# A change to a kernel

A Trainium2 kernel in Tile for eight cores. Each change is traced through the code before it is run; then its result is given, and at the end why.

## The inputs

From the reference program:

~~~python
D_MODEL = 1024
BATCH = 1
SEQ = 1024
DEPTH = 1
PLE_DIM = 256
EPS = 1e-6
NEG = -1e30
GDN_HEADS = 4
GDN_DK = 128
GDN_DV = 128
GDN_CONV = 4
GDN_CHUNK = 64
NSA_HEADS = 8
NSA_GROUPS = 2
NSA_HPG = NSA_HEADS // NSA_GROUPS
NSA_DK = 64
NSA_DV = 64
CMP_LEN = 32
CMP_STRIDE = 16
CMP_HIDDEN = 256
SEL_BLOCK = 64
SEL_TOPN = 16
SEL_QCHUNK = 64
WINDOW = 512
WIN_QBLOCK = 128
FORCED_SCORE = 1e9
D_FF = 2816
FFN_CONV = 3
IN_SPLITS = (
    GDN_HEADS * GDN_DK,
    GDN_HEADS * GDN_DK,
    GDN_HEADS * GDN_DV,
    GDN_HEADS * GDN_DV,
    GDN_HEADS,
    GDN_HEADS,
    NSA_HEADS * NSA_DK,
    NSA_GROUPS * NSA_DK,
    NSA_GROUPS * NSA_DV,
    NSA_GROUPS * NSA_DK,
    NSA_GROUPS * NSA_DV,
    NSA_GROUPS * NSA_DK,
    NSA_GROUPS * NSA_DV,
    NSA_HEADS * 3,
    2 * D_MODEL,
)
D_IN = sum(IN_SPLITS)
kernel_name = 'hybrid_gdn_nsa_convffn_layer'
~~~

The reference program's inputs, by name, type and shape, before any split over the cores:

~~~text
x: bfloat16 [1, 1024, 1024]
p: bfloat16 [1, 1, 1024, 256]
norm_mix_pre: bfloat16 [1, 1024]
w_in: bfloat16 [1, 1024, 5408]
conv_qkv: bfloat16 [1, 4, 1536]
a_log: bfloat16 [1, 4]
dt_bias: bfloat16 [1, 4]
gdn_norm: bfloat16 [1, 128]
cmp_pos_k: bfloat16 [1, 32, 64]
cmp_w1_k: bfloat16 [1, 2048, 256]
cmp_w2_k: bfloat16 [1, 256, 64]
cmp_pos_v: bfloat16 [1, 32, 64]
cmp_w1_v: bfloat16 [1, 2048, 256]
cmp_w2_v: bfloat16 [1, 256, 64]
w_a2d: bfloat16 [1, 512, 1024]
w_b2d: bfloat16 [1, 512, 1024]
w_o: bfloat16 [1, 1024, 1024]
norm_mix_post: bfloat16 [1, 1024]
norm_ffn_pre: bfloat16 [1, 1024]
w_up: bfloat16 [1, 1024, 5632]
conv_ffn: bfloat16 [1, 3, 5632]
conv_ffn_b: bfloat16 [1, 5632]
w_down: bfloat16 [1, 2816, 1024]
norm_ffn_post: bfloat16 [1, 1024]
w_ple: bfloat16 [1, 256, 1024]
w_ple_gate: bfloat16 [1, 1024, 1024]
norm_ple_post: bfloat16 [1, 1024]
~~~

## The kernel

This version passes the check below. Parts that the changes do not touch are left out, as marked.

~~~python
import numpy as np
import ml_dtypes
from concourse import mybir
import concourse.bass as bass
F32 = mybir.dt.float32
BF = mybir.dt.bfloat16
A = mybir.ActivationFunctionType
OP = mybir.AluOpType
AX = mybir.AxisListType.X
NEG = -1e30
EPS = 1e-6
O_QA, O_KA, O_VA, O_ZA, O_BA, O_AA, O_QB = 0, 512, 1024, 1536, 2048, 2052, 2056
O_KCM, O_VCM, O_KSL, O_VSL, O_KWI, O_VWI, O_GN, O_GM = 2568, 2696, 2824, 2952, 3080, 3208, 3336, 3360
DBG = None
def input_shard_spec():
    return {}
def _consts():
    bf = ml_dtypes.bfloat16
    p = np.arange(128)[:, None]
    f = np.arange(128)[None, :]
    parts = {}
    parts["ident"] = (p == f).astype(np.float32)
# ... lines 23 to 66 left out
def kernel(tc, ins, outs):
    nc = tc.nc
    V, S, G, T, SY = nc.vector, nc.scalar, nc.gpsimd, nc.tensor, nc.sync
# ... lines 70 to 75 left out
    gh = pid // 2
    half = pid % 2
    quart = (pid % 4) // 2
    blk = half * 4 + gh
    ds = bass.ds
    def dbg(name, ap):
        if DBG is not None:
            DBG(nc, name, ap)
    import contextlib
    seg_es = [contextlib.ExitStack()]
    def seg(set_name):
        seg_es[0].close()
        seg_es[0] = contextlib.ExitStack()
        ld = S.preload_act_table_set(set_name)
        tc.keep_in_program_order(ld)
        seg_es[0].enter_context(tc.issue_after(ld.ins))
    SET_LE, SET_SILU, SET_GELU, SET_TANH = "natural_log_exp_and_others", "silu_and_others", "gelu_apprx_tanh_and_others", "exp_and_others"
    x = ins["x"][0]
    w_in = ins["w_in"][0]
    es = contextlib.ExitStack()
    es.enter_context(tc.block(schedule_with_timeline_sim=True))
    cst = es.enter_context(tc.sbuf_pool(name="cst", bufs=1))
    wp = es.enter_context(tc.sbuf_pool(name="wp", bufs=6))
    keep = es.enter_context(tc.sbuf_pool(name="keep", bufs=1))
    def wchunk(shape, pool=None):
        pool = pool or wp
        return pool.tile(shape, BF, tag="wc", name="wc")
    CB = cst.tile([128, cb.shape[1]], BF, name="CB")
    idt = cst.tile([128, 128], BF, name="idt")
    CF = cst.tile([128, 256], F32, name="CF")
    def C(k):
        o, n = off[k]
        return CB[:, o:o + n]
    ident = idt[:]
    def bc(ap, shape):
        return ap.to_broadcast(shape)
    rows1 = cst.tile([128, 128], BF, name="rows1")
    V.memset(rows1[:], 0.0)
    ones_b = cst.tile([128, 128], BF, name="ones_b")
    V.memset(ones_b[:], 1.0)
    epsb = cst.tile([128, 4], F32, name="epsb")
# ... lines 117 to 121 left out
    pv = cst.tile([128, 128], F32, name="pv")
    cw0 = cst.tile([128, 88], F32, name="cw0")
    cw1 = cst.tile([128, 88], F32, name="cw1")
    zm = cst.tile([128, 9], F32, name="zm")
    V.memset(zm[:], 1.0)
    V.memset(zm[:, 0:1], 0.0)
    mhalf = cst.tile([128, 1], F32, name="mhalf")
    V.memset(mhalf[:], -0.5)
    hmask = cst.tile([128, 1], F32, name="hmask")
    V.tensor_copy(hmask[:], zm[:, ds(pid, 1)])
    hfm = cst.tile([128, 1], F32, name="hfm")
    V.tensor_copy(hfm[:], zm[:, ds(half, 1)])
    YAs = keep.tile([128, 10, 130], BF, name="YAs")
    YBs = keep.tile([64, 8, 130], BF, name="YBs")
    YAr = keep.tile([128, 8, 130], BF, name="YAr")
    YA = keep.tile([128, 4, 130], BF, name="YA")
    YB = keep.tile([128, 4, 130], BF, name="YB")
    gT = keep.tile([128, 16, 130], BF, name="gT")
    xres = keep.tile([128, 8, 130], BF, name="xres")
    pT = keep.tile([128, 2, 128], BF, name="pT")
# ... lines 142 to 144 left out
    sb = pa.enter_context(tc.sbuf_pool(name="sb", bufs=1))
    ps = pa.enter_context(tc.psum_pool(name="ps", bufs=2))
    def pbank(tag, shape=None, dt=F32, bufs=None):
        return ps.tile(shape or [128, 512], dt, tag=tag, bufs=bufs, name="ps_" + tag)
    def pj(shape=None, dt=F32):
        return pbank("pj", shape, dt, 2)
    def pg(shape=None, dt=F32):
        return pbank("pg", shape, dt, 3)
    def pn(shape=None, dt=F32):
        return pbank("pn", shape, dt, 3)
    def b2(name, shape=None):
        return sb.tile(shape or [128, 1024], BF, tag="b2", bufs=6, name=name)
    def g1(name, shape=None, tag="rot", bufs=3):
        return sb.tile(shape or [128, 4, 128], BF, tag=tag, bufs=bufs, name=name)
    def g2(name):
        return g1(name, tag=name, bufs=1)
    seg(SET_LE)
    SY.dma_start(out=idt[:], in_=cb_d[:, 0:128])
    xts = []
    for t in range(4):
        xt = b2("xt")
        SY.dma_start(out=xt[:], in_=x[ds(half * 512 + t * 128, 128), :])
        xts.append(xt)
    xh4 = sb.tile([4, 1024], BF, name="xh4")
    S.dma_start(out=xh4[:], in_=x[ds((half * 512 + 1020) % 1024, 4), :])
    for r, nm in enumerate(["norm_mix_pre", "norm_mix_post", "norm_ffn_pre", "norm_ffn_post", "norm_ple_post"]):
        S.dma_start(out=rows1[8 * r:8 * r + 8, :], in_=ins[nm][0].rearrange("(k p) -> k p", p=128))
    cq = ins["conv_qkv"][0]
    for i, o in ((0, 0), (1, 512), (2, 1024)):
        S.dma_start(out=rows1[40 + 4 * i:44 + 4 * i, :], in_=cq[:, ds(gh * 128 + o, 128)])
    S.dma_start(out=rows1[52:53, :], in_=ins["gdn_norm"][:, :])
    wv = w_in.rearrange("(k p) n -> p k n", p=128)
    wch = wi.tile([128, 8, 4, 128], BF, name="wch")
    wn = wi.tile([128, 8, 512], BF, name="wn")
    wtn = wi.tile([128, 8, 140], BF, name="wtn")
    wba = wi.tile([128, 8, 2], BF, name="wba")
    xT = wi.tile([128, 8, 516], BF, name="xT")
    xTn = wi.tile([128, 8, 256], BF, name="xTn")
    def wload(eng, dst, start, n):
        eng.dma_start(out=dst, in_=wv[:, :, ds(start, n)])
    wload(SY, wch[:, :, 0, :], gh * 128 + O_KA, 128)
    wload(SY, wch[:, :, 1, :], gh * 128 + O_QA, 128)
    wload(SY, wba[:, :, 0:1], gh + O_BA, 1)
    wload(SY, wba[:, :, 1:2], gh + O_AA, 1)
    wload(SY, wch[:, :, 2, :], gh * 128 + O_VA, 128)
    wload(SY, wn[:, :, 0:256], grp * 256 + O_QB, 256)
    wload(SY, wn[:, :, 256:320], grp * 64 + O_KSL, 64)
    wload(SY, wn[:, :, 320:384], grp * 64 + O_KWI, 64)
    wload(SY, wn[:, :, 384:448], grp * 64 + O_KCM, 64)
    wload(SY, wn[:, :, 448:512], grp * 64 + O_VCM, 64)
    wload(SY, wtn[:, :, 0:64], grp * 64 + O_VSL, 64)
    wload(SY, wtn[:, :, 64:128], grp * 64 + O_VWI, 64)
    wload(SY, wtn[:, :, 128:140], grp * 12 + O_GN, 12)
    adt = sb.tile([128, 2], BF, name="adt")
    SY.dma_start(out=adt[:, 0:1], in_=ins["a_log"][0:1, ds(gh, 1)].partition_broadcast(128).rearrange("p a b -> p (a b)"))
    SY.dma_start(out=adt[:, 1:2], in_=ins["dt_bias"][0:1, ds(gh, 1)].partition_broadcast(128).rearrange("p a b -> p (a b)"))
    wload(SY, wch[:, :, 3, :], gh * 128 + O_ZA, 128)
    SY.dma_start(out=CF[:], in_=cf_d[:, :])
    SY.dma_start(out=CB[:, 128:], in_=cb_d[:, 128:])
    QA = sb.tile([68, 1024], BF, name="QA")
    KS = sb.tile([68, 1024], BF, name="KS")
    KW = sb.tile([68, 1024], BF, name="KW")
    KC = sb.tile([68, 64], BF, name="KC")
    V.memset(KC[:], 0.0)
    av = aug_d[ds(pid, 1), :, :].rearrange("a r n -> (a r) n")
    SY.dma_start(out=QA[64:68, :], in_=av[:, 0:1024])
    SY.dma_start(out=KS[64:68, :], in_=av[:, 1024:2048])
    SY.dma_start(out=KW[64:68, :], in_=av[:, 1024:2048])
    SY.dma_start(out=KC[64:68, :], in_=av[:, 2048:2112])
    posr = sb.tile([32, 128], BF, name="posr")
    SY.dma_start(out=posr[:, 0:64], in_=ins["cmp_pos_k"][0])
    SY.dma_start(out=posr[:, 64:128], in_=ins["cmp_pos_v"][0])
    w2 = sb.tile([128, 2, 2, 64], BF, name="w2")
    SY.dma_start(out=w2[:, 0, :, :], in_=ins["cmp_w2_k"][0].rearrange("(h p) d -> p h d", p=128))
    SY.dma_start(out=w2[:, 1, :, :], in_=ins["cmp_w2_v"][0].rearrange("(h p) d -> p h d", p=128))
    gmw = []
    w1c = []
    for c in range(4):
        if c == 2:
            for q in range(2):
                wt = wchunk([128, 16, 256])
                for r, nm in enumerate(("cmp_w1_k", "cmp_w1_v")):
                    SY.dma_start(out=wt[64 * r:64 * r + 64], in_=ins[nm][0].rearrange("(q p d) h -> q d p h", d=64, q=2)[q])
                w1c.append(wt)
        wt = wchunk([128, 8, 512])
        SY.dma_start(out=wt[:], in_=wv[:, :, O_GM + 512 * c:O_GM + 512 * c + 512])
        gmw.append(wt)
    xown = sb.tile([128, 1024], BF, name="xown")
    xhal = sb.tile([16, 128], BF, name="xhal")
    SY.dma_start(out=xown[:], in_=x[ds(blk * 128, 128), :])
    SY.dma_start(out=xhal[:], in_=x[ds((blk * 128 + 1022) % 1024, 2), :].rearrange("r (k p) -> (r k) p", p=128))
    pown = sb.tile([128, 256], BF, name="pown")
    SY.dma_start(out=pown[:], in_=ins["p"][0, 0][ds(blk * 128, 128), :])
    crow0 = sb.tile([88, 128], BF, name="crow0")
    crow1 = sb.tile([88, 128], BF, name="crow1")
    cfr = ins["conv_ffn"][0]
    for r in range(2):
        SY.dma_start(out=crow0[44 * r:44 * r + 44, :], in_=cfr[r].rearrange("(i p) -> i p", p=128))
    SY.dma_start(out=crow1[0:44, :], in_=cfr[2].rearrange("(i p) -> i p", p=128))
    SY.dma_start(out=crow1[44:88, :], in_=ins["conv_ffn_b"][0].rearrange("(i p) -> i p", p=128))
    wab = []
    wt = wchunk([128, 4, 1024])
    SY.dma_start(out=wt[:], in_=ins["w_a2d"][0].rearrange("(k p) n -> p k n", p=128))
    wab.append(wt)
    wt = wchunk([128, 4, 1024])
    src = ins["w_b2d"][0].rearrange("(r i1 i0) n -> r i0 i1 n", r=8, i1=4)
    for r in range(8):
        SY.dma_start(out=wt[16 * r:16 * r + 16, :, :], in_=src[r])
    wab.append(wt)
    wo = []
    wo_v = ins["w_o"][0].rearrange("(k p) n -> p k n", p=128)
    for c in range(2):
        wt = wchunk([128, 8, 512])
        SY.dma_start(out=wt[:], in_=wo_v[:, :, 512 * c:512 * c + 512])
        wo.append(wt)
    pt = pg([128, 128], BF)
    T.transpose(pt[:], rows1[:], ident)
    V.tensor_copy(pv[:], pt[:])
    NW = lambda r, k: pv[:, 8 * r + k:8 * r + k + 1]
    ssx = sb.tile([128, 5], F32, name="ssx")
    rx = sb.tile([128, 5], F32, name="rx")
    def xnorm(t, xt, n):
        junk = b2("junk")
        S.activation(junk[0:n], xt[:], A.Square, accum_out=ssx[0:n, t:t + 1])
        S.activation(rx[0:n, t:t + 1], ssx[0:n, t:t + 1], A.Ln, scale=1.0 / 1024, bias=epsb[0:n, 0:1])
        S.activation(rx[0:n, t:t + 1], rx[0:n, t:t + 1], A.Exp, scale=-0.5)
        xs = b2("xs")
        V.tensor_scalar(xs[0:n], xt[:], rx[0:n, t:t + 1], None, op0=OP.mult)
        pt = pj([128, 8, 128], BF)
        for k in range(8):
            T.transpose(pt[:, k, 0:n], xs[0:n, 128 * k:128 * k + 128], ident[0:n, 0:n])
        return pt
    nw0 = bc(pv[:, 0:8].unsqueeze(2), [128, 8, 128])
    for t in range(4):
        pt = xnorm(t, xts[t], 128)
        V.tensor_tensor(xT[:, :, 4 + 128 * t:132 + 128 * t], pt[:], nw0, op=OP.mult)
        if t == 0:
            pt = xnorm(4, xh4, 4)
            V.scalar_tensor_tensor(xT[:, :, 0:4], pt[:, :, 0:4], hfm[:], nw0[:, :, 0:4], op0=OP.mult, op1=OP.mult)
    V.tensor_copy(xTn[:], xT[:, :, ds(quart * 256 + 4, 256)])
    def proj(i):
        p = pj()
        for k in range(8):
            T.matmul(p[:], lhsT=wch[:, k, i, :], rhs=xT[:, k, 4:516], start=(k == 0), stop=(k == 7))
        return p
    dg = sb.tile([128, 3, 4, 128], BF, name="dg")
    for i in range(3):
        for c in range(4):
            col = 40 + [4, 0, 8][i] + c
            V.tensor_scalar(dg[:, i, c, :], ident, pv[:, col:col + 1], None, op0=OP.mult)
    def gproj(i):
        raw = sb.tile([128, 515], BF, tag="raw", bufs=2, name="raw")
        sil = g1("sil", [128, 512], "sil", 3)
        ph_ = pg([128, 4])
        for k in range(8):
            T.matmul(ph_[:, 0:3], lhsT=wch[:, k, i, :], rhs=xT[:, k, 1:4], start=(k == 0), stop=(k == 7))
        V.tensor_copy(raw[:, 0:3], ph_[:, 0:3])
        p = proj(i)
        V.tensor_copy(raw[:, 3:515], p[:])
        q = pg()
        for c in range(4):
            T.matmul(q[:], lhsT=dg[:, i, c, :], rhs=raw[:, c:c + 512], start=(c == 0), stop=(c == 3))
        S.activation(sil[:], q[:], A.Silu)
        return sil
    seg(SET_SILU)
    kT = gproj(0)
    VS = sb.tile([128, 8, 65], BF, name="VS")
    VW = sb.tile([128, 8, 65], BF, name="VW")
    G.memset(VS[:, :, 64:65], 1.0)
    G.memset(VW[:, :, 64:65], 1.0)
    ba = sb.tile([128, 4, 2], F32, name="ba")
    gtr = sb.tile([128, 8, 3], F32, name="gtr")
    pba = pj([128, 4, 2])
    for t in range(4):
        for k in range(8):
            T.matmul(pba[:, t, :], lhsT=xT[:, k, 4 + 128 * t:132 + 128 * t], rhs=wba[:, k, :], start=(k == 0), stop=(k == 7))
    V.tensor_copy(ba[:], pba[:])
    qT = gproj(1)
    vT = gproj(2)
    EX = sb.tile([128, 792], BF, name="EX")
    QX = sb.tile([64, 8, 256], BF, name="QX")
    EXr = wi.tile([128, 8, 792], BF, name="EXr")
    QR = wi.tile([64, 8, 256], BF, name="QR")
    for m in (2, 3, 0, 1):
# ... lines 329 to 331 left out
        if m >= 2:
            V.tensor_copy(EX[:, 256 * m - 512:256 * m - 256], p[:])
        else:
            for j in range(2):
                V.tensor_scalar(QX[:, 2 * m + j, :], p[64 * j:64 * j + 64, :], 0.125, None, op0=OP.mult)
    V.tensor_copy(QX[:, 4:8, :], QX[:, 0:4, :])
    p = pj([128, 2, 140])
    for t in range(2):
        for k in range(8):
            T.matmul(p[:, t, :], lhsT=xTn[:, k, 128 * t:128 * t + 128], rhs=wtn[:, k, :], start=(k == 0), stop=(k == 7))
    V.tensor_copy(EX[:, 512:768].rearrange("p (t f) -> p t f", t=2), p[:, :, 0:128])
    V.tensor_copy(EX[:, 768:792].rearrange("p (t f) -> p t f", t=2), p[:, :, 128:140])
    ALL = [list(range(8))]
    with tc.collective(replica_groups=ALL, shared_outs=[EXr[:], QR[:]], sems=2, stream="kv") as cc:
        r0, r1 = cc.sems
        i0 = cc.remote_dma_broadcast_einops(EXr[:], EX[:], remote_sem=r0, repeat="R p f -> S p R f")
        i1 = cc.remote_dma_broadcast_einops(QR[:], QX[:], remote_sem=r1, rearrange="R p S f -> S p R f")
        cc.wait_inc(r0, i0, acquire=[EXr[:]])
        cc.wait_inc(r1, i1, acquire=[QR[:]])
    sz = g1("sz", [128, 512], "sz", 1)
    p = proj(3)
    S.activation(sz[:], p[:], A.Silu)
    seg(SET_LE)
    NCH = 4
    sc = lambda n, k=NCH: sb.tile([128, k], F32, name=n)
    z2 = sb.tile([128, 2, NCH], F32, name="z2")
# ... lines 358 to 361 left out
    zr = sb.tile([128, 2, NCH], F32, name="zr")
    V.tensor_scalar(zr[:], z2[:], 0.0, None, op0=OP.max)
    za = sb.tile([128, 2, NCH], F32, name="za")
    V.scalar_tensor_tensor(za[:], z2[:], -1.0, z2[:], op0=OP.mult, op1=OP.min)
# ... lines 366 to 375 left out
    gc = sb.tile([128, 2, NCH], F32, name="gc")
    V.tensor_copy(gc[:], pgc[:])
    ssq = pg([128, 2, NCH])
    for i, src in ((0, kT), (1, qT)):
# ... lines 380 to 383 left out
    lr = sb.tile([128, 2, NCH], F32, name="lr")
    S.activation(lr[:], ssq[:], A.Ln, bias=eps1)
    q3 = sb.tile([128, 3, NCH], F32, name="q3")
# ... lines 387 to 393 left out
    sp = sb.tile([128, 3, 3, NCH], BF, name="sp")
    rem = sb.tile([128, 3, NCH], F32, name="rem")
# ... lines 396 to 403 left out
    rws = sb.tile([12, 3, 128], BF, name="rws")
    V.tensor_copy(rws[:], prow[:])
    ex = sb.tile([128, 4, NCH], F32, name="ex")
# ... lines 407 to 414 left out
    def decay(row, mask):
        e = pg([128, 4, 128])
        for n in range(4):
            T.matmul(e[:, n, :], lhsT=rws[:, 0, :], rhs=sel[:, n, :], start=True, stop=False)
            T.matmul(e[:, n, :], lhsT=sel[:, n, :], rhs=rws[:, row, :], start=False, stop=False)
            T.matmul(e[:, n, :], lhsT=ident, rhs=C(mask), start=False, stop=True)
        E = g1("E")
        S.activation(E[:], e[:], A.Exp)
        return E
# ... lines 424 to 429 left out
    TT = [None, None]
    TM = [None, None]
    identb = bc(ident.unsqueeze(1), [128, 2, 128])
    identb4 = bc(ident.unsqueeze(1), [128, 4, 128])
    hs = lambda tag: sb.tile([128, 2, 128], BF, tag=tag, name=tag, bufs=2)
    for l in range(7):
        m = g1("MT")
        (V if l < 2 else G).tensor_tensor(m[:], LT[:], mask4("m%d" % l), op=OP.mult)
        for b in range(2):
            y = pg([128, 2, 128])
            for n in range(2):
                T.matmul(y[:, n, :], lhsT=m[:, 2 * b + n, :], rhs=(ident if l == 0 else TM[b][:, n, :]), start=True, stop=True)
            yn = hs("yn%d" % b)
            V.tensor_tensor(yn[:], identb, y[:], op=OP.subtract)
            tt = hs("tt%d" % b)
            if l == 0:
                V.tensor_tensor(tt[:], identb, m[:, 2 * b:2 * b + 2, :], op=OP.subtract)
                TT[b], TM[b] = tt, yn
                continue
            if l < 6:
                ptm = pg([128, 2, 128])
                for n in range(2):
                    T.matmul(ptm[:, n, :], lhsT=TT[b][:, n, :], rhs=yn[:, n, :], start=True, stop=True)
                tm = hs("tm%d" % b)
                S.copy(tm[:], ptm[:])
                TM[b] = tm
            ptt = pg([128, 2, 128])
            for n in range(2):
                T.matmul(ptt[:, n, :], lhsT=yn[:, n, :], rhs=TT[b][:, n, :], start=True, stop=True)
            if b == 0:
                S.copy(tt[:], ptt[:])
            else:
                V.tensor_copy(tt[:], ptt[:])
            TT[b] = tt
    TTn = lambda n: TT[n // 2][:, n % 2, :]
    Wp, KTl, Vp = g2("Wp"), g2("KTl"), g2("Vp")
    pk = pg([128, 4, 128], BF)
    for n in range(4):
        T.transpose(pk[:, n, :], kT[:, 128 * n:128 * n + 128], ident)
    V.tensor_tensor(Wp[:], pk[:], bc(ex[:, 1, :].unsqueeze(2), [128, 4, 128]), op=OP.mult)
    V.tensor_tensor(KTl[:], pk[:], bc(ex[:, 2, :].unsqueeze(2), [128, 4, 128]), op=OP.mult)
    pk = pg([128, 4, 128], BF)
    for n in range(4):
        T.transpose(pk[:, n, :], vT[:, 128 * n:128 * n + 128], ident)
    V.tensor_tensor(Vp[:], pk[:], bc(ex[:, 0, :].unsqueeze(2), [128, 4, 128]), op=OP.mult)
    E2 = decay(2, "LT")
    kq = pg([128, 4, 128])
    for n in range(4):
        T.matmul(kq[:, n, :], lhsT=kT[:, 128 * n:128 * n + 128], rhs=qT[:, 128 * n:128 * n + 128], start=True, stop=True)
    V.tensor_tensor(QKT[:], kq[:], E2[:], op=OP.mult)
    e3 = pg([128, 4, 128])
    for n in range(4):
        T.matmul(e3[:, n, :], lhsT=sel[:, n, :], rhs=rws[:, 2, :], start=True, stop=True)
# ... lines 483 to 502 left out
    def scan(S0b, S0f, n_steps, tag):
        Sb = [S0b]
        f = S0f
        for n in range(n_steps):
# ... lines 507 to 511 left out
            nb_ = sb.tile([128, 128], BF, name="Sb%s%d" % (tag, n))
# ... lines 513 to 517 left out
            if n < n_steps - 1:
                nf = sb.tile([128, 128], F32, tag="Sf", bufs=2, name="Sf")
# ... lines 520 to 531 left out
    S0f = sb.tile([128, 128], F32, name="S0f")
    S0b = sb.tile([128, 128], BF, name="S0b")
# ... lines 534 to 537 left out
    U = g1("U")
    oT = g1("oT", [128, 512])
    osq = g1("osq", [128, 512])
    G.memset(YAs[:], 0.0)
    G.memset(YBs[:, 0, 0:2], 0.0)
    pu = pg([128, 4, 128])
    for n in range(4):
        T.matmul(pu[:, n, :], lhsT=WcT[:, n, :], rhs=Sb[n], start=True, stop=True)
    V.tensor_tensor(U[:], U0[:], pu[:], op=OP.subtract)
    po = pg([128, 4, 128])
    for n in range(4):
        T.matmul(po[:, n, :], lhsT=Sb[n], rhs=qd[:, n, :], start=True, stop=False)
        T.matmul(po[:, n, :], lhsT=U[:, n, :], rhs=QKT[:, n, :], start=False, stop=True)
    pof = po[:].rearrange("p a b -> p (a b)")
    S.activation(osq[:], pof, A.Square)
    pss = pg([128, 512])
    T.matmul(pss[:], lhsT=ones_b[:], rhs=osq[:], start=True, stop=True)
    rg = sb.tile([128, 512], F32, name="rg")
    S.activation(rg[:], pss[:], A.Ln, scale=1.0 / 128, bias=eps1)
    S.activation(rg[:], rg[:], A.Exp, scale=-0.5)
    V.scalar_tensor_tensor(oT[:], pof, pv[:, 52:53], sz[:], op0=OP.mult, op1=OP.mult)
    yat = g1("yat")
    V.tensor_tensor(yat[:], oT[:].rearrange("p (s f) -> p s f", s=4), rg[:].rearrange("p (s f) -> p s f", s=4), op=OP.mult)
    yav = YAs[:].rearrange("p (b two) f -> p b two f", two=2)
    V.tensor_copy(yav[:, 0:4, ds(half, 1), 2:130].rearrange("p b o f -> p b (o f)"), yat[:])
    V.tensor_copy(yav[:, 1:4, ds(half, 1), 0:2].rearrange("p b o f -> p b (o f)"), yat[:, 0:3, 126:128])
    V.tensor_copy(YAs[:, ds(half * 7 + 1, 1), 0:2], yat[:, 3:4, 126:128])
    dbg("YAs", YAs[:])
    gsl = ds(grp * 4, 4)
    v2 = lambda ap: ap.rearrange("p (a b f) -> p a b f", a=2, b=2)
    w2_ = lambda ap: ap.rearrange("p (b a) f -> p a b f", a=2)
    V.tensor_copy(v2(KS[0:64, :]), w2_(EXr[0:64, gsl, 0:256]))
    V.tensor_copy(v2(QA[0:64, :]), w2_(QR[:, gsl, :]))
    V.tensor_copy(v2(KW[0:64, :]), w2_(EXr[64:128, gsl, 0:256]))
    for br, VV in ((0, VS), (1, VW)):
        for a in range(2):
            V.tensor_copy(VV[:, 4 * a:4 * a + 4, 0:64].rearrange("p (b c) f -> p b c f", b=2),
                          EXr[:, ds(grp * 4 + a, 2, step=2), 512:768].rearrange("p b (c f) -> p b c f", c=2)[:, :, :, 64 * br:64 * br + 64])
    gt12 = sb.tile([128, 8, 12], F32, name="gt12")
    for a in range(2):
# ... lines 578 to 580 left out
    mp = sb.tile([128, 3, 8, 2], F32, name="mp")
    V.memset(mp[:], -3e38)
    for i in range(8):
        for br, K in ((1, KS), (2, KW)):
            k0 = 0 if br == 1 else max(0, i - 4)
            tiles = list(range(k0, i + 1))
            for s0 in range(0, len(tiles), 4):
                ts = tiles[s0:s0 + 4]
                p = pn()
                w = 128 * len(ts)
                masks = [(ts.index(i), "GT")] if i in ts else []
                if br == 2 and i - 4 in ts:
                    masks.append((ts.index(i - 4), "LE"))
                T.matmul(p[:, 0:w], lhsT=QA[:, 128 * i:128 * i + 128], rhs=K[:, 128 * ts[0]:128 * ts[0] + w], start=True, stop=not masks)
                for mi, (o, m) in enumerate(masks):
                    T.matmul(p[:, 128 * o:128 * o + 128], lhsT=ident, rhs=C(m), start=False, stop=mi == len(masks) - 1)
                V.reduce_max(mp[:, br, i, s0 // 4:s0 // 4 + 1], p[:, 0:w], axis=AX)
    posT = sb.tile([128, 32], F32, name="posT")
    pp = pn([128, 32], BF)
    T.transpose(pp[:], posr[:], ident[0:32, 0:32])
    V.tensor_copy(posT[:], pp[:])
    X1 = b2("X1", [128, 64, 16])
    X2 = b2("X2", [128, 64, 16])
    for X, po_ in ((X1, 0), (X2, 16)):
        for a in range(2):
            V.tensor_tensor(X[:, 32 * a:32 * a + 32, :].rearrange("p (b n) c -> p b n c", b=2),
                            EXr[:, ds(grp * 4 + a, 2, step=2), 256:512].rearrange("p b (n c) -> p b n c", c=16),
                            bc(posT[:, po_:po_ + 16].unsqueeze(1).unsqueeze(1), [128, 2, 16, 16]), op=OP.add)
    phs = [pn([128, 2, 64]) for _ in range(2)]
    for s in range(2):
        pr = slice(64 * s, 64 * s + 64)
        for hd in range(2):
            for c in range(32):
                rhs = X1[pr, 0:63, c] if c < 16 else X2[pr, 1:64, c - 16]
                T.matmul(phs[s][:, hd, 0:63], lhsT=w1c[c // 16][pr, c % 16, 128 * hd:128 * hd + 128], rhs=rhs, start=(c == 0), stop=(c == 31))
    hid = sb.tile([128, 4, 64], BF, name="hid")
    GC = 2.0 * 0.7978845608028654
    hx = sb.tile([128, 4, 64], F32, tag="tmp", name="hx", bufs=2)
    hu = sb.tile([128, 4, 64], F32, tag="tmp", name="hu", bufs=2)
    for s in range(2):
        sl = slice(2 * s, 2 * s + 2)
        V.tensor_copy(hx[:, sl, 0:63], phs[s][:, :, 0:63])
        V.tensor_tensor(hu[:, sl, 0:63], hx[:, sl, 0:63], hx[:, sl, 0:63], op=OP.mult)
# ... lines 624 to 629 left out
    VC = sb.tile([64, 65], BF, name="VC")
# ... lines 631 to 640 left out
    gt = sb.tile([128, 8, 3], F32, name="gt")
# ... lines 642 to 644 left out
    p = pn()
    T.matmul(p[:], lhsT=ident, rhs=C("mc"), start=True, stop=False)
    for i in range(8):
        T.matmul(p[:, 64 * i:64 * i + 64], lhsT=QA[:, 128 * i:128 * i + 128], rhs=KC[:], start=False, stop=(i == 7))
    V.reduce_max(mp[:, 0, :, 0], p[:].rearrange("p (i n) -> p i n", n=64), axis=AX)
    nm = sb.tile([128, 3, 8], BF, name="nm")
    mm = sb.tile([128, 3, 8], F32, name="mm")
    V.tensor_tensor(mm[:], mp[:, :, :, 0], mp[:, :, :, 1], op=OP.max)
    V.tensor_scalar(nm[:], mm[:], -1e29, -1.0, op0=OP.max, op1=OP.mult)
    acc = sb.tile([128, 8, 64], F32, name="acc")
    yb = sb.tile([128, 8, 64], BF, name="yb")
    den = sb.tile([128, 3, 8], F32, name="den")
    for g_ in range(2):
        for br in (1, 2, 0):
            K = (KC, KS, KW)[br]
            dm = sb.tile([128, 4, 128], BF, tag="dm", name="dm", bufs=2)
            V.tensor_tensor(dm[:], identb4, bc(nm[:, br, 4 * g_:4 * g_ + 4].unsqueeze(2), [128, 4, 128]), op=OP.mult)
            dmf = dm[:].rearrange("p a b -> p (a b)")
            PTs = {}
            if br == 0:
                p = pn([64, 512])
                T.matmul(p[:], lhsT=K[:], rhs=QA[:, 512 * g_:512 * g_ + 512], start=True, stop=False)
                T.matmul(p[:], lhsT=ident[0:64, 0:64], rhs=C("mct")[0:64, 512 * g_:512 * g_ + 512], start=False, stop=False)
                T.matmul(p[:], lhsT=ones_b[:, 0:64], rhs=dmf, start=False, stop=True)
                P = sb.tile([64, 512], BF, tag="PT", name="PC", bufs=8)
                S.activation(P[:], p[:], A.Exp)
                PTs[0] = (P, 4 * g_, 4 * g_ + 3)
            else:
                for kt in range(0, 4 * g_ + 4):
                    lo = max(kt, 4 * g_)
                    hi = 4 * g_ + 3 if br == 1 else min(4 * g_ + 3, kt + 4)
                    if hi < lo:
                        continue
# ... lines 678 to 686 left out
                    P = sb.tile([128, 512], BF, tag="PT", name="PT", bufs=8)
# ... lines 688 to 703 left out
            else:
                tmp = sb.tile([128, 4, 64], F32, tag="tmp", name="tmp", bufs=2)
# ... lines 706 to 710 left out
        pt = pn([64, 4, 128], BF)
        for qi in range(4):
            T.transpose(pt[:, qi, :], yb[:, 4 * g_ + qi, :], ident)
        ybv = YBs[:].rearrange("p (b two) f -> p b two f", two=2)
        V.tensor_copy(ybv[:, :, g_, 2:130], pt[:])
        G.tensor_copy(ybv[:, 1:4, g_, 0:2], ybv[:, 0:3, g_, 128:130])
    G.tensor_copy(ybv[:, 0, 1, 0:2], ybv[:, 3, 0, 128:130])
    dbg("YBs", YBs[:])
    xTo = sb.tile([128, 8, 130], BF, name="xTo")
    G.tensor_copy(xTo[:], xT[:, :, ds(gh * 128 + 2, 130)])
    for c0 in range(0, 16, 3):
        n = min(3, 16 - c0)
        p = pj([128, 3, 130])
        for ci in range(n):
            c = c0 + ci
            for k in range(8):
                T.matmul(p[:, ci, :], lhsT=gmw[c // 4][:, k, 128 * (c % 4):128 * (c % 4) + 128], rhs=xTo[:, k, :], start=(k == 0), stop=(k == 7))
        V.tensor_copy(gT[:, c0:c0 + n, :], p[:, 0:n, :])
    pt = pj([128, 8, 128], BF)
    for k in range(8):
        T.transpose(pt[:, k, :], xown[:, 128 * k:128 * k + 128], ident)
    V.tensor_copy(xres[:, :, 2:130], pt[:])
    pt = pj([128, 2, 8], BF)
    T.transpose(pt[:].rearrange("p r k -> p (r k)"), xhal[:], ident[0:16, 0:16])
    V.tensor_scalar(xres[:, :, 0:2], pt[:].rearrange("p r k -> p k r"), hmask[:], None, op0=OP.mult)
    pt = pj([128, 2, 128], BF)
    for k in range(2):
        T.transpose(pt[:, k, :], pown[:, 128 * k:128 * k + 128], ident)
    V.tensor_copy(pT[:], pt[:])
    for cr, cw in ((crow0, cw0), (crow1, cw1)):
        pt = pj([128, 88], BF)
        T.transpose(pt[:], cr[:], ident[0:88, 0:88])
        V.tensor_copy(cw[:], pt[:])
    seg(SET_TANH)
    S.activation(gT[:], gT[:], A.Tanh, scale=0.5)
    seg(SET_LE)
    with tc.collective(replica_groups=ALL, shared_outs=[YAr[:]], sems=1, stream="ya") as cc:
# ... lines 748 to 762 left out
    nq = [0]
    def wchunk2(shape):
        i = nq[0]
        nq[0] += 1
        return wchunk(shape, wp if i < 2 else wq if i < 8 else wz if i < 9 else wp if i < 15 else wq)
# ... lines 768 to 770 left out
        wt = wchunk2([128, 8, 2, 256])
# ... lines 772 to 778 left out
        wt = wchunk2([128, 4, 1024])
        SY.dma_start(out=wt[:, 0:n, :], in_=wdv[:, 4 * c:4 * c + n, :])
# ... lines 781 to 784 left out
        wt = wchunk2([128, 8, 512])
        SY.dma_start(out=wt[:], in_=wpgv[:, :, 512 * c:512 * c + 512])
        wpg.append(wt)
    wpl = wchunk2([128, 2, 1024])
    SY.dma_start(out=wpl[:], in_=ins["w_ple"][0].rearrange("(k p) n -> p k n", p=128))
    w3r = pb.tile([128, 1024], BF, name="w3r")
    w4r = pb.tile([128, 1024], BF, name="w4r")
    for wr, nm in ((w3r, "norm_ffn_post"), (w4r, "norm_ple_post")):
        SY.dma_start(out=wr[:], in_=ins[nm][0:1, :].partition_broadcast(128).rearrange("p a b -> p (a b)"))
    mx = pb.tile([128, 8, 130], BF, name="mx")
    groups = ((0, 3), (3, 3), (6, 2))
    bank = lambda tag, shape, n: psb.tile(shape, F32, tag=tag, bufs=n, name="psb_" + tag)
    for c0, n in groups:
        res = []
        for Y, w, go in ((YA, wab[0], 0), (YB, wab[1], 8)):
# ... lines 800 to 803 left out
            m = pb.tile([128, 3, 130], F32, tag="mxt", name="mxt", bufs=4)
# ... lines 805 to 808 left out
    def sumsq_rsqrt(sq, ncol, scale, bias2, name):
        p = bank("mm", [128, ncol], 3)
        for k in range(8):
            T.matmul(p[:], lhsT=ones_b[:], rhs=sq[:, k, :], start=(k == 0), stop=(k == 7))
        r = pb.tile([128, ncol], F32, name="r_" + name)
        S.activation(r[:], p[:], A.Ln, scale=scale, bias=eps1)
        if bias2 is None:
            S.activation(r[:], r[:], A.Exp, scale=-0.5)
        else:
            S.activation(r[:], r[:], A.Exp, scale=-0.5, bias=bias2)
        return r
    sq = pb.tile([128, 8, 130], BF, tag="sq", name="sq", bufs=2)
    mo = []
    for c0, n in groups:
# ... lines 823 to 830 left out
    h1 = pb.tile([128, 8, 130], F32, name="h1")
    sq2 = pb.tile([128, 8, 130], BF, tag="sq", name="sq2", bufs=2)
    tmo = pb.tile([128, 8, 130], F32, tag="tmo", name="tmo")
    for (c0, n), p in zip(groups, mo):
# ... lines 835 to 839 left out
    hn = pb.tile([128, 8, 130], BF, name="hn")
# ... lines 841 to 844 left out
    ff = pb.tile([128, 22, 128], BF, name="ff")
    h1b = pb.tile([128, 8, 130], BF, tag="sq", name="h1b", bufs=2)
    G.tensor_copy(h1b[:, :, 0:128], h1[:, :, 2:130])
    h1t = pb.tile([128, 1024], BF, name="h1t")
    ptb = lambda: psb.tile([128, 8, 128], BF, tag="mm", bufs=3, name="ptb")
    pd = [bank("dn%d" % j, [128, 512], 1) for j in range(2)]
    for i in range(22):
        halves = []
        for gi in range(2):
# ... lines 854 to 857 left out
            t0 = pb.tile([128, 128], F32, tag="t0", name="t0", bufs=4)
            S.activation(t0[:], p[:, 2:130], A.Identity, scale=cw1[:, ch:ch + 1], bias=cw1[:, 44 + ch:45 + ch])
            t1 = pb.tile([128, 128], F32, tag="t1", name="t1", bufs=4)
            V.scalar_tensor_tensor(t1[:], p[:, 1:129], cw0[:, 44 + ch:45 + ch], t0[:], op0=OP.mult, op1=OP.add)
            t2 = pb.tile([128, 128], F32 if gi == 0 else BF, tag="t2%d" % gi, name="t2", bufs=4)
            V.scalar_tensor_tensor(t2[:], p[:, 0:128], cw0[:, ch:ch + 1], t1[:], op0=OP.mult, op1=OP.add)
            halves.append(t2)
        ge = pb.tile([128, 128], BF, tag="ge", name="ge", bufs=4)
# ... lines 866 to 880 left out
    jk = pb.tile([128, 8, 130], BF, tag="sq", name="jk", bufs=2)[:].rearrange("p a b -> p (a b)")
    ss = pb.tile([128, 4], F32, name="ss")
    rr = pb.tile([128, 4], F32, name="rr")
    def rsq(c, eps):
        G.tensor_tensor(rr[:, 3:4], ss[:, 0:1], ss[:, 1:2], op=OP.add)
        G.tensor_scalar(rr[:, 2:3], rr[:, 3:4], 1.0 / 1024, eps, op0=OP.mult, op1=OP.add)
        G.tensor_tensor(rr[:, c:c + 1], rr[:, 2:3], mhalf[:], op=OP.pow)
        return rr[:, c:c + 1]
    pw = pb.tile([128, 1024], F32, tag="pw", name="pw")
# ... lines 890 to 893 left out
    h2b = pb.tile([128, 1024], BF, name="h2b")
    h2 = pb.tile([128, 1024], F32, name="h2")
    h2T = pb.tile([128, 8, 128], BF, name="h2T")
    for j in range(2):
        V.scalar_tensor_tensor(h2b[:, hs_[j]], pw[:, hs_[j]], r3, h1t[:, hs_[j]], op0=OP.mult, op1=OP.add)
    pt = ptb()
# ... lines 900 to 909 left out
    e = pb.tile([128, 8, 130], F32, tag="tmo", name="e")[:].rearrange("p a b -> p (a b)")
    th = pb.tile([128, 1024], F32, tag="pw", name="th")
    ot = pb.tile([128, 1024], BF, name="ot")
# ... lines 913 to 920 left out
    every = pb.tile([128, 8, 1024], BF, name="every")
# ... lines 922 to 928 left out
        (SY, S)[t].dma_start(out=ov[:, :, t, :], in_=ev[:, :, t, :])
# ... lines 930 to 932 left out
~~~

## The check

Each version is built for the chip and then run in the instruction-level simulator with its race detector on. The run must end, and the outputs must be finite and agree with the reference within bounds. A version can fail by a data race, a semaphore race, a deadlock, NaN or inf, wrong values, a read of memory that it has not written, or a refusal by the build. The simulator fills memory that was never written with NaN and refuses most reads of bytes that still belong to an earlier tile. Tile gives a tile its slot at its first write; tiles of one tag take their slots in the order in which the code first writes them, while other ready work may be reordered; a deadlock over slots is found when the kernel is built.

## Change 1, to the kernel above

~~~diff
--- before.py
+++ after.py
@@ -109,7 +109,9 @@
     ident = idt[:]
     def bc(ap, shape):
         return ap.to_broadcast(shape)
-    rows1 = cst.tile([128, 128], BF, name="rows1")
+    rows0 = cst.tile([32, 128], BF, name="rows0")
+    rows1 = cst.tile([64, 128], BF, name="rows1")
+    V.memset(rows0[:], 0.0)
     V.memset(rows1[:], 0.0)
     ones_b = cst.tile([128, 128], BF, name="ones_b")
     V.memset(ones_b[:], 1.0)
@@ -153,26 +155,25 @@
     def pn(shape=None, dt=F32):
         return pbank("pn", shape, dt, 3)
     def b2(name, shape=None):
-        return sb.tile(shape or [128, 1024], BF, tag="b2", bufs=6, name=name)
+        return sb.tile(shape or [128, 1024], BF, tag="b2", bufs=4, name=name)
     def g1(name, shape=None, tag="rot", bufs=3):
         return sb.tile(shape or [128, 4, 128], BF, tag=tag, bufs=bufs, name=name)
     def g2(name):
         return g1(name, tag=name, bufs=1)
     seg(SET_LE)
+    xh4 = sb.tile([4, 1024], BF, name="xh4")
+    SY.dma_start(out=xh4[:], in_=x[ds((half * 512 + 1020) % 1024, 4), :])
     SY.dma_start(out=idt[:], in_=cb_d[:, 0:128])
+    row8 = lambda nm: ins[nm][0].rearrange("(k p) -> k p", p=128)
+    S.dma_start(out=rows0[0:8, :], in_=row8("norm_mix_pre"))
+    cq = ins["conv_qkv"][0]
+    for i, o in ((0, 0), (1, 512), (2, 1024)):
+        S.dma_start(out=rows0[8 + 4 * i:12 + 4 * i, :], in_=cq[:, ds(gh * 128 + o, 128)])
     xts = []
     for t in range(4):
-        xt = b2("xt")
+        xt = sb.tile([128, 1024], BF, tag="b2", bufs=4, name="xt")
         SY.dma_start(out=xt[:], in_=x[ds(half * 512 + t * 128, 128), :])
         xts.append(xt)
-    xh4 = sb.tile([4, 1024], BF, name="xh4")
-    S.dma_start(out=xh4[:], in_=x[ds((half * 512 + 1020) % 1024, 4), :])
-    for r, nm in enumerate(["norm_mix_pre", "norm_mix_post", "norm_ffn_pre", "norm_ffn_post", "norm_ple_post"]):
-        S.dma_start(out=rows1[8 * r:8 * r + 8, :], in_=ins[nm][0].rearrange("(k p) -> k p", p=128))
-    cq = ins["conv_qkv"][0]
-    for i, o in ((0, 0), (1, 512), (2, 1024)):
-        S.dma_start(out=rows1[40 + 4 * i:44 + 4 * i, :], in_=cq[:, ds(gh * 128 + o, 128)])
-    S.dma_start(out=rows1[52:53, :], in_=ins["gdn_norm"][:, :])
     wv = w_in.rearrange("(k p) n -> p k n", p=128)
     wch = wi.tile([128, 8, 4, 128], BF, name="wch")
     wn = wi.tile([128, 8, 512], BF, name="wn")
@@ -187,6 +188,7 @@
     wload(SY, wba[:, :, 0:1], gh + O_BA, 1)
     wload(SY, wba[:, :, 1:2], gh + O_AA, 1)
     wload(SY, wch[:, :, 2, :], gh * 128 + O_VA, 128)
+    wload(SY, wch[:, :, 3, :], gh * 128 + O_ZA, 128)
     wload(SY, wn[:, :, 0:256], grp * 256 + O_QB, 256)
     wload(SY, wn[:, :, 256:320], grp * 64 + O_KSL, 64)
     wload(SY, wn[:, :, 320:384], grp * 64 + O_KWI, 64)
@@ -195,10 +197,12 @@
     wload(SY, wtn[:, :, 0:64], grp * 64 + O_VSL, 64)
     wload(SY, wtn[:, :, 64:128], grp * 64 + O_VWI, 64)
     wload(SY, wtn[:, :, 128:140], grp * 12 + O_GN, 12)
+    for r, nm in enumerate(["norm_mix_post", "norm_ffn_pre"]):
+        SY.dma_start(out=rows1[8 * r:8 * r + 8, :], in_=row8(nm))
+    SY.dma_start(out=rows1[32:33, :], in_=ins["gdn_norm"][:, :])
     adt = sb.tile([128, 2], BF, name="adt")
     SY.dma_start(out=adt[:, 0:1], in_=ins["a_log"][0:1, ds(gh, 1)].partition_broadcast(128).rearrange("p a b -> p (a b)"))
     SY.dma_start(out=adt[:, 1:2], in_=ins["dt_bias"][0:1, ds(gh, 1)].partition_broadcast(128).rearrange("p a b -> p (a b)"))
-    wload(SY, wch[:, :, 3, :], gh * 128 + O_ZA, 128)
     SY.dma_start(out=CF[:], in_=cf_d[:, :])
     SY.dma_start(out=CB[:, 128:], in_=cb_d[:, 128:])
     QA = sb.tile([68, 1024], BF, name="QA")
@@ -217,21 +221,22 @@
     w2 = sb.tile([128, 2, 2, 64], BF, name="w2")
     SY.dma_start(out=w2[:, 0, :, :], in_=ins["cmp_w2_k"][0].rearrange("(h p) d -> p h d", p=128))
     SY.dma_start(out=w2[:, 1, :, :], in_=ins["cmp_w2_v"][0].rearrange("(h p) d -> p h d", p=128))
+    EX = sb.tile([128, 792], BF, name="EX")
     gmw = []
     w1c = []
     for c in range(4):
         if c == 2:
             for q in range(2):
                 wt = wchunk([128, 16, 256])
+                if q == 0:
+                    G.tensor_copy(wt[0:1, 0, 0:1], EX[0:1, 0:1])
                 for r, nm in enumerate(("cmp_w1_k", "cmp_w1_v")):
                     SY.dma_start(out=wt[64 * r:64 * r + 64], in_=ins[nm][0].rearrange("(q p d) h -> q d p h", d=64, q=2)[q])
                 w1c.append(wt)
         wt = wchunk([128, 8, 512])
         SY.dma_start(out=wt[:], in_=wv[:, :, O_GM + 512 * c:O_GM + 512 * c + 512])
         gmw.append(wt)
-    xown = sb.tile([128, 1024], BF, name="xown")
     xhal = sb.tile([16, 128], BF, name="xhal")
-    SY.dma_start(out=xown[:], in_=x[ds(blk * 128, 128), :])
     SY.dma_start(out=xhal[:], in_=x[ds((blk * 128 + 1022) % 1024, 2), :].rearrange("r (k p) -> (r k) p", p=128))
     pown = sb.tile([128, 256], BF, name="pown")
     SY.dma_start(out=pown[:], in_=ins["p"][0, 0][ds(blk * 128, 128), :])
@@ -257,30 +262,31 @@
         wt = wchunk([128, 8, 512])
         SY.dma_start(out=wt[:], in_=wo_v[:, :, 512 * c:512 * c + 512])
         wo.append(wt)
-    pt = pg([128, 128], BF)
-    T.transpose(pt[:], rows1[:], ident)
-    V.tensor_copy(pv[:], pt[:])
+    pt = pg([128, 32], BF)
+    T.transpose(pt[:], rows0[:], ident[0:32, 0:32])
+    V.tensor_copy(pv[:, 64:96], pt[:])
     NW = lambda r, k: pv[:, 8 * r + k:8 * r + k + 1]
     ssx = sb.tile([128, 5], F32, name="ssx")
     rx = sb.tile([128, 5], F32, name="rx")
     def xnorm(t, xt, n):
-        junk = b2("junk")
+        junk = sb.tile([128, 1024], BF, tag="junk", bufs=1, name="junk")
         S.activation(junk[0:n], xt[:], A.Square, accum_out=ssx[0:n, t:t + 1])
         S.activation(rx[0:n, t:t + 1], ssx[0:n, t:t + 1], A.Ln, scale=1.0 / 1024, bias=epsb[0:n, 0:1])
         S.activation(rx[0:n, t:t + 1], rx[0:n, t:t + 1], A.Exp, scale=-0.5)
-        xs = b2("xs")
+        xs = sb.tile([128, 1024], BF, tag="xs", bufs=2, name="xs")
         V.tensor_scalar(xs[0:n], xt[:], rx[0:n, t:t + 1], None, op0=OP.mult)
         pt = pj([128, 8, 128], BF)
         for k in range(8):
             T.transpose(pt[:, k, 0:n], xs[0:n, 128 * k:128 * k + 128], ident[0:n, 0:n])
         return pt
-    nw0 = bc(pv[:, 0:8].unsqueeze(2), [128, 8, 128])
+    nw0 = bc(pv[:, 64:72].unsqueeze(2), [128, 8, 128])
+    pt = xnorm(4, xh4, 4)
+    V.scalar_tensor_tensor(xT[:, :, 0:4], pt[:, :, 0:4], hfm[:], nw0[:, :, 0:4], op0=OP.mult, op1=OP.mult)
     for t in range(4):
         pt = xnorm(t, xts[t], 128)
         V.tensor_tensor(xT[:, :, 4 + 128 * t:132 + 128 * t], pt[:], nw0, op=OP.mult)
-        if t == 0:
-            pt = xnorm(4, xh4, 4)
-            V.scalar_tensor_tensor(xT[:, :, 0:4], pt[:, :, 0:4], hfm[:], nw0[:, :, 0:4], op0=OP.mult, op1=OP.mult)
+    xown = sb.tile([128, 1024], BF, tag="xs", bufs=2, name="xown")
+    SY.dma_start(out=xown[:], in_=x[ds(blk * 128, 128), :])
     V.tensor_copy(xTn[:], xT[:, :, ds(quart * 256 + 4, 256)])
     def proj(i):
         p = pj()
@@ -290,7 +296,7 @@
     dg = sb.tile([128, 3, 4, 128], BF, name="dg")
     for i in range(3):
         for c in range(4):
-            col = 40 + [4, 0, 8][i] + c
+            col = 72 + [4, 0, 8][i] + c
             V.tensor_scalar(dg[:, i, c, :], ident, pv[:, col:col + 1], None, op0=OP.mult)
     def gproj(i):
         raw = sb.tile([128, 515], BF, tag="raw", bufs=2, name="raw")
@@ -321,7 +327,13 @@
     V.tensor_copy(ba[:], pba[:])
     qT = gproj(1)
     vT = gproj(2)
-    EX = sb.tile([128, 792], BF, name="EX")
+    sz = g1("sz", [128, 512], "sz", 1)
+    p = proj(3)
+    S.activation(sz[:], p[:], A.Silu)
+    seg(SET_LE)
+    pt = pg([128, 64], BF)
+    T.transpose(pt[:], rows1[:], ident[0:64, 0:64])
+    V.tensor_copy(pv[:, 8:64], pt[:, 0:56])
     QX = sb.tile([64, 8, 256], BF, name="QX")
     EXr = wi.tile([128, 8, 792], BF, name="EXr")
     QR = wi.tile([64, 8, 256], BF, name="QR")
@@ -348,10 +360,6 @@
         i1 = cc.remote_dma_broadcast_einops(QR[:], QX[:], remote_sem=r1, rearrange="R p S f -> S p R f")
         cc.wait_inc(r0, i0, acquire=[EXr[:]])
         cc.wait_inc(r1, i1, acquire=[QR[:]])
-    sz = g1("sz", [128, 512], "sz", 1)
-    p = proj(3)
-    S.activation(sz[:], p[:], A.Silu)
-    seg(SET_LE)
     NCH = 4
     sc = lambda n, k=NCH: sb.tile([128, k], F32, name=n)
     z2 = sb.tile([128, 2, NCH], F32, name="z2")
@@ -456,10 +464,7 @@
             ptt = pg([128, 2, 128])
             for n in range(2):
                 T.matmul(ptt[:, n, :], lhsT=yn[:, n, :], rhs=TT[b][:, n, :], start=True, stop=True)
-            if b == 0:
-                S.copy(tt[:], ptt[:])
-            else:
-                V.tensor_copy(tt[:], ptt[:])
+            S.copy(tt[:], ptt[:])
             TT[b] = tt
     TTn = lambda n: TT[n // 2][:, n % 2, :]
     Wp, KTl, Vp = g2("Wp"), g2("KTl"), g2("Vp")
@@ -555,7 +560,7 @@
     rg = sb.tile([128, 512], F32, name="rg")
     S.activation(rg[:], pss[:], A.Ln, scale=1.0 / 128, bias=eps1)
     S.activation(rg[:], rg[:], A.Exp, scale=-0.5)
-    V.scalar_tensor_tensor(oT[:], pof, pv[:, 52:53], sz[:], op0=OP.mult, op1=OP.mult)
+    V.scalar_tensor_tensor(oT[:], pof, pv[:, 40:41], sz[:], op0=OP.mult, op1=OP.mult)
     yat = g1("yat")
     V.tensor_tensor(yat[:], oT[:].rearrange("p (s f) -> p s f", s=4), rg[:].rearrange("p (s f) -> p s f", s=4), op=OP.mult)
     yav = YAs[:].rearrange("p (b two) f -> p b two f", two=2)
@@ -603,7 +608,7 @@
     X2 = b2("X2", [128, 64, 16])
     for X, po_ in ((X1, 0), (X2, 16)):
         for a in range(2):
-            V.tensor_tensor(X[:, 32 * a:32 * a + 32, :].rearrange("p (b n) c -> p b n c", b=2),
+            G.tensor_tensor(X[:, 32 * a:32 * a + 32, :].rearrange("p (b n) c -> p b n c", b=2),
                             EXr[:, ds(grp * 4 + a, 2, step=2), 256:512].rearrange("p b (n c) -> p b n c", c=16),
                             bc(posT[:, po_:po_ + 16].unsqueeze(1).unsqueeze(1), [128, 2, 16, 16]), op=OP.add)
     phs = [pn([128, 2, 64]) for _ in range(2)]
@@ -649,8 +654,11 @@
     V.reduce_max(mp[:, 0, :, 0], p[:].rearrange("p (i n) -> p i n", n=64), axis=AX)
     nm = sb.tile([128, 3, 8], BF, name="nm")
     mm = sb.tile([128, 3, 8], F32, name="mm")
-    V.tensor_tensor(mm[:], mp[:, :, :, 0], mp[:, :, :, 1], op=OP.max)
-    V.tensor_scalar(nm[:], mm[:], -1e29, -1.0, op0=OP.max, op1=OP.mult)
+    for br in (1, 2, 0):
+        for g_ in range(2):
+            gs = slice(4 * g_, 4 * g_ + 4)
+            V.tensor_tensor(mm[:, br, gs], mp[:, br, gs, 0], mp[:, br, gs, 1], op=OP.max)
+            V.tensor_scalar(nm[:, br, gs], mm[:, br, gs], -1e29, -1.0, op0=OP.max, op1=OP.mult)
     acc = sb.tile([128, 8, 64], F32, name="acc")
     yb = sb.tile([128, 8, 64], BF, name="yb")
     den = sb.tile([128, 3, 8], F32, name="den")
@@ -658,7 +666,7 @@
         for br in (1, 2, 0):
             K = (KC, KS, KW)[br]
             dm = sb.tile([128, 4, 128], BF, tag="dm", name="dm", bufs=2)
-            V.tensor_tensor(dm[:], identb4, bc(nm[:, br, 4 * g_:4 * g_ + 4].unsqueeze(2), [128, 4, 128]), op=OP.mult)
+            G.tensor_tensor(dm[:], identb4, bc(nm[:, br, 4 * g_:4 * g_ + 4].unsqueeze(2), [128, 4, 128]), op=OP.mult)
             dmf = dm[:].rearrange("p a b -> p (a b)")
             PTs = {}
             if br == 0:
@@ -725,7 +733,7 @@
             c = c0 + ci
             for k in range(8):
                 T.matmul(p[:, ci, :], lhsT=gmw[c // 4][:, k, 128 * (c % 4):128 * (c % 4) + 128], rhs=xTo[:, k, :], start=(k == 0), stop=(k == 7))
-        V.tensor_copy(gT[:, c0:c0 + n, :], p[:, 0:n, :])
+        S.copy(gT[:, c0:c0 + n, :], p[:, 0:n, :])
     pt = pj([128, 8, 128], BF)
     for k in range(8):
         T.transpose(pt[:, k, :], xown[:, 128 * k:128 * k + 128], ident)
~~~

### Trace

1. Hunks in order.
 - `rows1` splits into `rows0` [32,128] and `rows1` [64,128], both memset.
 - `b2` goes from 6 to 4 slots. `xh4` moves to the SY queue. `rows0` takes `norm_mix_pre` and the conv rows; the `xt` tiles keep tag `b2`.
 - The z-gate load `wch[:, :, 3, :]` moves earlier. `rows1` takes two norms at rows 0 to 15 and `gdn_norm` at row 32.
 - `EX` is now created before the weight loop, and a GpSimd copy `EX[0:1, 0:1]` to `wt[0:1, 0, 0:1]` is added. `xown` leaves this place.
 - The `rows0` transpose fills `pv[:, 64:96]`. `junk` has its own tag (1 slot), and `xs` has its own tag (2 slots), shared by `xown`.
 - `nw0` reads `pv[:, 64:72]`; the halo norm runs first; the conv column base is 72.
 - `sz`, `proj(3)` and `seg(SET_LE)` move ahead of the collective. The `rows1` transpose fills `pv[:, 8:64]`.
 - `tt` is always copied on ScalarE. `gdn_norm` is read at `pv[:, 40:41]`. `X1`/`X2` adds go to GpSimd. `nm` is formed in six pieces. `dm` goes to GpSimd. The `gT` copy goes to ScalarE.

2. Do the `pv` columns match the rows? `rows0` rows 0 to 7 become pv 64 to 71, which `nw0` reads. Conv rows 8+4i to 11+4i become 72+4i to 75+4i. For i=0 in `dg`, `col = 72 + 4 + c` gives 76 to 79, the block loaded with o=512; the old base gave 44 to 47, the same block. For i=2, 80 to 83 is the o=1024 block. `rows0` rows 20 to 31 hold the memset zeros. The transposes are legal in shape: [32,128] in, [128,32] out with a 32-square identity, then [64,128] with a 64-square one. Column j of the second lands at pv 8+j: `norm_mix_post` at 8 to 15, `norm_ffn_pre` at 16 to 23, `gdn_norm` at 40, which `pv[:, 40:41]` reads. `NW(1, k)` and `NW(2, k)` keep their columns. Columns 0 to 7 are not written in the printed lines; whether a left-out line calls `NW(0, k)` cannot be seen. The two last norms are loaded separately as `w3r` and `w4r`. The columns agree.

3. Do the tag changes deadlock? `b2` is first written by four `xt` DMAs, one slot each. `junk` and `xs` no longer draw from it, so `X1` and `X2` take slots of `xt` tiles after their norms have read them. `xs` is first written for the halo, then t=0, 1, 2, 3; `xown` is sixth. With two slots, `xown` reuses the slot last held by t=2 (halo 0, t=0 in 1, t=1 in 0, t=2 in 1, t=3 in 0, `xown` in 1). The t=2 transposes precede it and depend on nothing later. `xown` is not needed until its own transposes, and no `xs` follows it. With `junk` at one slot, each Square waits only for the release of the previous `junk`. No cycle appears.

4. Does space grow? `b2` loses 2 × 2048 = 4096 bytes, and `xown` loses its own 2048. `junk` adds 2048 and `xs` adds 4096. That nets to zero; `rows0` adds 256 bytes. `EX` only moves its allocation line. The growth is small.

5. The added GpSimd copy comes next. The lines are, in order:
 `EX = sb.tile([128, 792], BF, name="EX")`
 then, inside c == 2, q == 0,
 `G.tensor_copy(wt[0:1, 0, 0:1], EX[0:1, 0:1])`.
 Trips c=0 and c=1 only allocate a chunk and load `gmw`. Trip c=2, q=0 allocates `wt` and executes the copy. Is there any write of `EX` before this line? Between the allocation and the copy the lines are contiguous in the hunk: two empty lists, `wchunk` and `gmw` DMAs. None names `EX`.

6. Who writes `EX`? `V.tensor_copy(EX[:, 256 * m - 512:256 * m - 256], p[:])` for m=2 and 3, and the two copies into columns 512 to 768 and 768 to 792. All stand after `vT = gproj(2)`, far later in the trace. The old version created `EX` just there, so its first access was a write.

7. Can the dependency tracking turn this read into one that follows the write? Dependencies come from the access history in traced order. At the copy there is no earlier write of `EX`, so there is no read-after-write edge to draw. The later write at m=2 can only be ordered after the read, as a write after a read. The apparent purpose, holding the `cmp_w1_k` load until the projection is done, therefore is not achieved. The copy reads `EX[0:1, 0:1]` with nothing in it; moreover a tile gets its slot at its first write, and `EX` has had none. No schedule respecting that order gives valid bytes.

8. Is the value harmless? The `cmp_w1_k` DMA for r=0 overwrites `wt[0:64]`, including element [0,0,0], after the copy. So the garbage would not reach an output. That does not save the access itself: the check fails a read of memory the version has not written. The finding stands: a read of an unwritten tile, on every core and every run.

9. Remaining places. `sz` and `proj(3)`: `wch[:, :, 3, :]` is loaded earlier, and Silu is still issued before the moved `seg(SET_LE)`, so the table set is right. The `S.copy` calls under SET_LE are plain copies, and the Trainium skill states that copy is filler in every table set.

10. GpSimd operands: `X1` and `X2` read `EXr` and `posT`, `dm` reads `idt` and `nm`; all are in SBUF, so the rule that GpSimd cannot reach PSUM is kept. `gT` is copied from PSUM by ScalarE, which can read it.

11. `nm` pieces: for br=1, `mp[:, 1, gs, 0]` and `[..., 1]` are filled by memset and `reduce_max`; br=0 is written just above. Slices 0:4 and 4:8 over three branches cover all 24 entries before `dm` reads any. The same numbers result.

12. Ranking: the only fault found is step 7, certain because the order is fixed by the printed lines. It is met early, before the norms' results matter. The builder may report it as a tile with no slot or the simulator as unwritten bytes; either way the cause is a read before any write. The forecast is a failure by a read of never-written memory.

Verdict before the run: it reads memory that it has not written, or goes out of bounds (chance of passing: 5 in 100).

### Result

The version read memory that it had not written, or went out of bounds.

~~~text
concourse.bass_interp.WorkerFailure: Worker process crashed during simulation: 1 (exit code 1), 2 (exit code 1), 3 (exit code 1), 4 (exit code 1), 5 (exit code 1), 6 (exit code 1), 7 (exit code 1), 8 (exit code 1)
Worker 1 raised RuntimeError: Attempt to read data for sbuf tensor EX_213 (id: 46) accessed memory that's uninitialized
(The other workers' errors are in this exception's `raised`, and on stderr.)
~~~

## Trying a fix

Steps 5 to 7 found it: the uninitialized tensor `EX_213` is the `EX` whose element `[0:1, 0:1]` the added GpSimd copy reads. A repair can trace the gated load after a write of `EX`, with all later `wc` chunks following it so that slot order stays.

~~~diff
--- before.py
+++ after.py
@@ -225,5 +225,5 @@
     gmw = []
     w1c = []
-    for c in range(4):
+    def gchunk(c):
         if c == 2:
             for q in range(2):
@@ -237,4 +237,6 @@
         SY.dma_start(out=wt[:], in_=wv[:, :, O_GM + 512 * c:O_GM + 512 * c + 512])
         gmw.append(wt)
+    for c in range(2):
+        gchunk(c)
     xhal = sb.tile([16, 128], BF, name="xhal")
     SY.dma_start(out=xhal[:], in_=x[ds((blk * 128 + 1022) % 1024, 2), :].rearrange("r (k p) -> (r k) p", p=128))
@@ -248,19 +250,4 @@
     SY.dma_start(out=crow1[0:44, :], in_=cfr[2].rearrange("(i p) -> i p", p=128))
     SY.dma_start(out=crow1[44:88, :], in_=ins["conv_ffn_b"][0].rearrange("(i p) -> i p", p=128))
-    wab = []
-    wt = wchunk([128, 4, 1024])
-    SY.dma_start(out=wt[:], in_=ins["w_a2d"][0].rearrange("(k p) n -> p k n", p=128))
-    wab.append(wt)
-    wt = wchunk([128, 4, 1024])
-    src = ins["w_b2d"][0].rearrange("(r i1 i0) n -> r i0 i1 n", r=8, i1=4)
-    for r in range(8):
-        SY.dma_start(out=wt[16 * r:16 * r + 16, :, :], in_=src[r])
-    wab.append(wt)
-    wo = []
-    wo_v = ins["w_o"][0].rearrange("(k p) n -> p k n", p=128)
-    for c in range(2):
-        wt = wchunk([128, 8, 512])
-        SY.dma_start(out=wt[:], in_=wo_v[:, :, 512 * c:512 * c + 512])
-        wo.append(wt)
     pt = pg([128, 32], BF)
     T.transpose(pt[:], rows0[:], ident[0:32, 0:32])
@@ -354,4 +341,21 @@
     V.tensor_copy(EX[:, 512:768].rearrange("p (t f) -> p t f", t=2), p[:, :, 0:128])
     V.tensor_copy(EX[:, 768:792].rearrange("p (t f) -> p t f", t=2), p[:, :, 128:140])
+    for c in range(2, 4):
+        gchunk(c)
+    wab = []
+    wt = wchunk([128, 4, 1024])
+    SY.dma_start(out=wt[:], in_=ins["w_a2d"][0].rearrange("(k p) n -> p k n", p=128))
+    wab.append(wt)
+    wt = wchunk([128, 4, 1024])
+    src = ins["w_b2d"][0].rearrange("(r i1 i0) n -> r i0 i1 n", r=8, i1=4)
+    for r in range(8):
+        SY.dma_start(out=wt[16 * r:16 * r + 16, :, :], in_=src[r])
+    wab.append(wt)
+    wo = []
+    wo_v = ins["w_o"][0].rearrange("(k p) n -> p k n", p=128)
+    for c in range(2):
+        wt = wchunk([128, 8, 512])
+        SY.dma_start(out=wt[:], in_=wo_v[:, :, 512 * c:512 * c + 512])
+        wo.append(wt)
     ALL = [list(range(8))]
     with tc.collective(replica_groups=ALL, shared_outs=[EXr[:], QR[:]], sems=2, stream="kv") as cc:
~~~

The copy now follows the m=2 write of `EX[:, 0:256]`, so it reads a written element and the `cmp_w1_k` load really waits for it. The ten `wc` chunks keep their order over six slots, and every printed use stands later. No tile is added. The risks are a left-out use of a moved list, which is unlikely, and a second fault of change 1, such as unwritten `pv` columns, hidden until now. Chance of passing: 80 in 100.

The patched version passed the check.

The run confirms that the read now has a written source; it was not run on a chip. The patch cures the fault. It also moves `gmw` chunks 2 and 3, `wab` and `wo` to a later place in the code, which keeps the order of first writes under the tag `wc`. The copied element lies in `wt[0:64]` of q=0, so the copy itself gives a data dependency to that load alone. The wait is made on the SY sequencer before the DMA is dispatched, so any load that the schedule places behind it on SY is held as well. The printed lines do not show whether the `cmp_w1_v` load and the q=1 chunk stand behind it there.

## Why change 1 failed

Tile draws dependencies from accesses in the order in which the code makes them. A read with no earlier write gets no producer, and a later write can only be held behind it. Before the change, `EX` was created just ahead of its first write and nothing read it earlier.

On a chip the copied element is overwritten by the load `wt[64 * r:64 * r + 64]` for r=0, so the stray value reaches no output. What the code loses is only the delay.

The trace in hindsight. The forecast was right. Steps 5 to 7 decided it, and they hold. Step 8's remark that the garbage reaches no output also holds. Step 3's slot count (`xown` sixth, slot 1) and step 4's byte sums recount correctly: 2 × 2048 + 2048 freed, 2048 + 4096 added, 256 more for `rows0`. Step 12 left open whether build or simulator would object; the message shows that the simulator did. The failing run did not test steps 9 to 11; the patched version keeps those changes and passed with them all together. Step 2 left any unseen `NW(0, k)` open, since it rested on left-out lines.

To carry over. When a dummy read is added to delay a load until a tile is written, check that the bytes which the read takes are written earlier in the code, by the write that the load is to wait for; Tile orders accesses as traced and cannot wait for a later writer.
